# A change to a kernel

A Trainium2 kernel in raw Bass. Each change is traced through the code before it is run; then its result is given, and at the end why.

## The inputs

From the reference program:

~~~python
D_MODEL = 1024
BATCH = 1
SEQ = 256
DEPTH = 2
GRID_W = 64
CTX_LEN = 256
N_EVEN = (DEPTH + 1) // 2
N_ODD = DEPTH // 2
MIX_WIDTH = D_MODEL
DA_HEADS = 4
DA_DK = 64
DA_DV = 2 * DA_DK
MLA_HEADS = 4
MLA_NOPE = 128
MLA_ROPE = 64
MLA_V = 128
MLA_Q_LORA = 256
MLA_KV_LORA = 128
EV_IN = 3 * DA_HEADS * 2 * DA_DK + MLA_Q_LORA + MLA_KV_LORA + MLA_ROPE
NA_HEADS = 16
NA_DH = 64
NA_KH = 8
NA_KW = 16
D_FF = -(-8 * D_MODEL // (3 * 256)) * 256
ROPE_THETA = 10000.0
Q_BLOCK = 128
EPS = 1e-6
NEG_INF = -1e30
CHUNK = 64
PE_DIM = 256
M_HEADS = 4
M_DK = 256
M_DV = 256
M_QK = M_HEADS * M_DK
M_V = M_HEADS * M_DV
CONV_K = 4
R_HEADS = 4
R_DK = 256
R_DV = 512
R_QK = R_HEADS * R_DK
R_V = R_HEADS * R_DV
ROPE_BASE = 10000.0
D_FF_2 = 4 * D_MODEL
IN_SIZES = (M_QK, M_QK, M_V, M_V, M_HEADS, M_HEADS, R_QK, R_QK, R_V, R_V, D_MODEL, D_MODEL)
N_IN = M_QK * 2 + M_V * 2 + M_HEADS * 2 + R_QK * 2 + R_V * 2 + D_MODEL * 2
F_GATE_OFFSET = M_QK * 2 + M_V * 2 + M_HEADS
def setup_inputs(seed=0):
    out = dict(first_inputs(seed))
    for name, value in second_inputs(seed + 1).items():
        if name != "x":
            out[name + "_2"] = value
    return out
def setup_inputs(seed=0):
    import zlib
    import numpy as np
    out = dict(_drawn_inputs(seed))
    spreads = {}
    factors = {'da_q_g': 5.784,
     'da_k_g': 5.042,
     'da_lq1': 200.0,
     'da_lk1': 3.212,
     'da_lq2': 3.305,
     'mla_q_a_g': 8.0,
     'mla_kv_a_g': 5.48,
     'mla_q_g': 8.0,
     'mla_k_g': 8.0,
     'mla_kr_g': 8.0,
     'na_q_g': 8.0,
     'na_k_g': 8.0,
     'na_rpb': 5.832,
     'conv_b_2': 8.0,
     'm_norm_g_2': 3.234,
     'r_norm_g_2': 3.182,
     'b_ff2_2': 3.392,
     'norm3_g_2': 21.02,
     'b_ff1_2': 3.148}
    for name, (base, spread) in spreads.items():
        noise = np.random.default_rng([zlib.crc32(name.encode()), seed]).standard_normal(out[name].shape)
        drawn = base * np.exp(spread * noise) if base else spread * noise
        out[name] = __import__('jax').numpy.asarray(drawn.astype(out[name].dtype))
    for name, factor in factors.items():
        out[name] = (out[name] * factor).astype(out[name].dtype)
    return out
~~~

## The kernel

This version passes the check below. Parts that the changes do not touch are left out, as marked.

~~~python
from contextlib import ExitStack
import numpy as np
import concourse.bass as bass
from concourse import mybir
ALU = mybir.AluOpType
ACT = mybir.ActivationFunctionType
F32 = mybir.dt.float32
F32R = mybir.dt.float32r
AX_X = mybir.AxisListType.X
P = 128
D = 1024
KD = D // P
# ... lines 13 to 35 left out
HI_RING = 3
AHEAD = HI_RING - 1
# ... lines 38 to 44 left out
def spans(items):
    at, out = 0, {}
    for name, n in items:
        out[name] = (at, at + n)
        at += n
    return out, at
# ... lines 51 to 80 left out
class Event:
    def __init__(self, sem, name, plan):
        self.sem, self.name, self.plan, self.count = sem, name, plan, 0
    def now(self, *step, by=1):
        self.count += by
        self.plan[(self.name, step)] = self.count
        return self.sem, by
    def after(self, *step):
        return self.sem, self.plan.get((self.name, step), 1)
    def alias(self, *step):
        self.plan[(self.name, step)] = self.count
# ... lines 92 to 122 left out
def build_program(nc, plan, ins, out):
    x_d, ctx_d, chunks_d, cols_d, rows_d, tabs_d, modb_d, rel_d, brows_d, bgate_d, wgate_d, nrows_d, pT_d = ins
    ctx = ExitStack()
    with ctx:
        def sb(name, shape):
            return ctx.enter_context(nc.sbuf_tensor(name, shape, F32))
        def ev(name):
            return Event(ctx.enter_context(nc.semaphore(name)), name, plan)
# ... lines 131 to 137 left out
        def place(name, n, dt=F32, at=None):
            start = cursor[0] if at is None else at
            if at is None:
# ... lines 141 to 150 left out
        X = place("X", 4 * D)[0][:, :].rearrange("p (t d) -> p t d", t=4)
        xn_, xn_at = place("xn", 4 * D)
        xnr_, _ = place("xn_r", 4 * D, F32R, xn_at)
        G = place("G", 4096)[0]
        SCR = place("SCR", 2048)[0]
# ... lines 156 to 167 left out
        stat = place("stat", 216)[0]
# ... lines 169 to 187 left out
        xn = xn_[:, :].rearrange("p (t d) -> p t d", t=4)
# ... lines 189 to 191 left out
        v = {"z": z0, "y4": xn}
# ... lines 193 to 200 left out
        probs = {"da": free_a[:, 0:3072].rearrange("p (b i k) -> p b i k", b=3, i=2),
                 "mla": free_a[:, 0:2048].rearrange("p (b i k) -> p b i k", b=4, i=1),
                 "na": SCR[:, 0:2048].rearrange("p (b i k) -> p b i k", b=4, i=1)}
        mix4 = free_a[:, 3072:4096].rearrange("p (b k) -> p b k", b=2)
        probsT = {"da": SCR[:, 0:1024], "mla": free_a[:, 3072:4096], "na": X[:, 2, :]}
# ... lines 206 to 221 left out
        mv = free_a[:, 2048:4096].rearrange("p (t c) -> p t c", t=2)
        mo = free_b[:, 2048:4096].rearrange("p (t c) -> p t c", t=2)
        gm, gr = X[:, 2:4, :], xn[:, 2:4, :]
        hm = [xn[:, t, :] for t in range(2)]
# ... lines 226 to 228 left out
        merged = SCR[:, :].rearrange("p (t c) -> p t c", t=2)
# ... lines 230 to 233 left out
        tab_in, x_in, rel_in, wgate_in = ev("tab_in"), ev("x_in"), [ev("rel_in0"), ev("rel_in1")], ev("wgate_in")
# ... lines 235 to 240 left out
        vec_chain, act_chain = ev("vec_chain"), ev("act_chain")
# ... lines 242 to 247 left out
        cond_ready, mod_rows, mod_turned = ev("cond_ready"), ev("mod_rows"), ev("mod_turned")
# ... lines 249 to 268 left out
        def copy_plan():
# ... lines 270 to 274 left out
            for l, tiles in ((0, 4), (1, 4)):
                add(("mix", l), 8, tiles, parts(hT[4]), kind=("mod", 0))
# ... lines 277 to 303 left out
        def _(pe):
# ... lines 305 to 311 left out
            def take_raw(st, l):
                c = state["c"]
                state["c"] += 1
                plan.setdefault(("first chunk", st, l), c)
                pe.wait_ge(*w_in[c % RING].after(c))
                return c, ring[:, c % RING, :].rearrange("p (k n) -> p k n", k=KC)
            def take_chunk(st, l, k_tiles=KC):
                c = state["c"]
                state["c"] += 1
                plan.setdefault(("first chunk", st, l), c)
# ... lines 322 to 327 left out
            def ends(mm, c, st, l, j, g=0):
                mm.then_inc(*projected.now(st, l, j, g))
                plan[("last chunk", st, l, j)] = c
# ... lines 331 to 337 left out
            def project_tok(st, l, n, k_tiles, lhs, groups=1, freed=stored, n0=0, biased=False, need=None):
                for j in range(n0, n0 + n):
                    if biased:
                        plan[("bias", state["c"])] = state["b"]
                        state["b"] += 1
                    for kg in range(-(-k_tiles // KC)):
# ... lines 344 to 346 left out
                        for g in range(groups):
# ... lines 348 to 357 left out
                            elif g == groups - 1:
                                mm.then_inc(*projected.now(("chunk", c)))
                        used(c)
            def project_feat(st, l, n, rhs, groups=1, freed=stored, n0=0, need=None):
                for j in range(n0, n0 + n):
                    for kg in range(2):
# ... lines 364 to 366 left out
                        for g in range(groups):
# ... lines 368 to 379 left out
                            elif g == groups - 1:
                                mm.then_inc(*projected.now(("chunk", c)))
# ... lines 382 to 403 left out
            def norm(key, tiles):
                turn(key, KD, tiles, lambda b, t: xn[:, t, b * P:(b + 1) * P], ready=lambda t: normed.after(key, t))
                return copied(key)
# ... lines 407 to 455 left out
            def modulation(l, part):
                if l == 0:
                    pe.wait_ge(*cond_ready.after())
                cond = small[:, 0:16].rearrange("p (k c) -> p k c", c=2)
                def turn_rows(j):
                    if (l, j) == (0, 0):
                        pe.wait_ge(*tab_in.after())
                    pe.wait_ge(*mod_rows.after(l, j))
                    for s in range(4):
                        at = 8 * j + 2 * s
                        mm = pe.transpose(PS[:, 4, at:at + 2], SCR[0:2, (j % 4) * 512 + s * P:(j % 4) * 512 + s * P + P],
                                          ident[0:2, 0:2])
                    mm.then_inc(*mod_turned.now(l, j))
                j0 = sum(MOD_PARTS[l][:part])
                claim(4)
                for j in range(j0, j0 + MOD_PARTS[l][part]):
                    claim(j % 4)
                    for kg in range(2):
                        c, w = take_raw("mod", l)
                        for kt in range(4):
                            mm = pe.matmul(PS[0:2, j % 4, :], cond[:, 4 * kg + kt, :], w[:, kt, :],
                                           start=kg == 0 and kt == 0, stop=kg == 1 and kt == 3)
                        mm.then_inc(*projected.now("mod", l, j, kg))
                        used(c)
                    reader[j % 4] = mod_rows.after(l, j)
                    if j > j0:
                        turn_rows(j - 1)
                turn_rows(j)
                reader[4] = mod_stored.after(l, part)
# ... lines 485 to 492 left out
            def even_attention():
                gates(0)
                modulation(1, 0)
# ... lines 496 to 501 left out
                modulation(1, 1)
# ... lines 503 to 507 left out
                for st, first, k_tiles, width in (("uq", 0, 2, 384), ("ukv", 2, 1, 512)):
                    c, w = take_chunk(st, 0, 1)
                    for t in range(4):
                        pair = t % 2
                        claim(2 * pair, 2 * pair + 1)
                        for half in range(2):
                            for kt in range(k_tiles):
                                at = kt * 2 * width + half * width
                                mm = product(PS[:, 2 * pair + half, 0:width], tokens(cT)(first + kt, t),
                                             [a[:, 0, at:at + width] for a in w], kt == 0, kt == k_tiles - 1)
# ... lines 518 to 520 left out
                modulation(1, 2)
# ... lines 522 to 528 left out
                modulation(1, 3)
            def swiglu(l, tiles):
                g = tiles // 2
                need = norm(("ffn", l), tiles)
# ... lines 533 to 539 left out
            modulation(0, 0)
            need = norm(("mix", 0), 4)
            project_tok("ev_in", 0, 4, KD, tokens(hT[4]), 2, need=need)
            even_attention()
            turn("y0", KD, 4, lambda b, t: xn[:, t, b * P:(b + 1) * P], ready=lambda t: y_ready.after("ev", 0))
            project_tok("w_out", 0, 2, KD, tokens(hT[4]), 2, need=copied("y0"))
            swiglu(0, 4)
            need = norm(("mix", 1), 4)
# ... lines 548 to 558 left out
            def scores_pair(l, kind, h, qkT):
                b = 4 if kind == "m" else 4 + h % 2
                claim(b)
                for s in range(2):
                    cols = slice(0, 256) if s == 0 else slice(256, 384)
                    for j in range(2):
                        mm = pe.matmul(PS[:, b, cols], qkT[:, 8 + 2 * h + j, s * P:(s + 1) * P],
# ... lines 566 to 573 left out
            def values_pair(l, kind, h, val, dv):
                pe.wait_ge(*probs_ready.after(kind, l, h))
                pb = SCR[:, 384 * (h % 2):384 * (h % 2) + 384]
# ... lines 577 to 588 left out
            for l in range(2):
                lhs = tokens(hT[2])
                pe.wait_ge(*norm(("n1", l), 2)(1))
# ... lines 592 to 594 left out
                for gate in range(2):
                    for kt in range(KD):
                        at = (l * KD + kt) * 8 + 4 * gate
                        mm = product(PS[0:4, 4, gate * 256:gate * 256 + 256], (wgh[:, at:at + 4], wgl[:, at:at + 4]),
# ... lines 599 to 610 left out
                project_tok("mv", l, 2, KD, lhs, biased=True)
# ... lines 612 to 614 left out
                for h in range(R_H):
                    scores_pair(l, "m", h, mqkT)
                    project_tok("rv", l, 1, KD, lhs, n0=h, biased=True)
                    if h >= 1:
                        values_pair(l, "m", h - 1, mv, 256)
                project_tok("rg", l, 1, KD, lhs, biased=True)
                values_pair(l, "m", R_H - 1, mv, 256)
# ... lines 622 to 636 left out
                need = norm(("n2", l), 2)
                for part in range(2):
                    project_feat("ff1", l, 4, hT[2], freed=ff_acted, n0=4 * part, need=need)
                    need = None
                    for nb in range(2):
                        if part == 1:
                            plan[("bias", state["c"])] = state["b"]
                            state["b"] += 1
                        for kg in range(4):
# ... lines 646 to 658 left out
                            else:
                                mm.then_inc(*projected.now(("chunk", c)))
                            used(c)
                need = norm(("n3", l), 2)
                project_tok("pe_g", l, 2, KD, lhs, freed=tok_acted, need=need)
                pe.wait_ge(*pT_ready.after(l))
                c, w = take_chunk("w_pe", l, 2)
                for j in range(2):
                    claim(2 * j, 2 * j + 1)
                    for t in range(2):
                        for kt in range(2):
                            at = kt * 256 + t * P
                            mm = product(PS[:, 2 * j + t, :], [a[:, at:at + P] for a in pT2],
                                         [a[:, kt, j * 512:(j + 1) * 512] for a in w], kt == 0, kt == 1)
                    ends(mm, c, "w_pe", l, j)
                    reader[2 * j] = reader[2 * j + 1] = stored.after("w_pe", l, j, 0)
                used(c)
            plan["split chunks"] = split
        @block.sync
        def _(sp):
            def first(st, l):
                return plan.get(("first chunk", st, l), -9)
            sp.dma_start(colt[:, :], cols_d).then_inc(*cols_in.now(by=16))
            sp.dma_start(ring[:, 0, :], chunks_d[0]).then_inc(*w_in[0].now(0, by=16))
            sp.dma_start(tabt[:, :], tabs_d).then_inc(*tab_in.now(by=16))
            sp.dma_start(rowt[:, :], rows_d.partition_broadcast(P)).then_inc(*tab_in.now(by=16))
# ... lines 685 to 691 stand in the diff
                    sp.dma_start(bgate[:, :, :], bgate_d).then_inc(*wgate_in.now(by=16))
                if c >= RING:
                    sp.wait_ge(*projected.after("used", c - RING))
                if c == first("w_out", 1) + AHEAD:
                    for part in range(2):
                        if part == 0:
                            sp.wait_ge(*projected.after("od_kv", 1, 3, 1))
                        else:
                            sp.wait_ge(*turned.after("nak", 7))
                            sp.wait_ge(*copied_v.after("nak", 6))
                            sp.wait_ge(*copied_s.after("nak", 7))
                        heads = slice(part * 8, part * 8 + 8)
                        for t in range(TX):
                            for half in range(2):
                                row0 = NA_KH - 1 - (2 * t + half)
                                src = rel_d[:, heads, row0:row0 + NA_ROWS, :].rearrange("q h i c -> q h (i c)")
                                sp.dma_start(v["rel"][part][64 * half:64 * half + 64, t], src
                                             ).then_inc(*rel_in[part].now(by=16))
                for l in range(2):
                    if c == first("mqk", l) + RING:
                        sp.wait_ge(*(x_ready.after("ffn_out", 1) if l == 0 else x_ready.after("w_pe", 0)))
# ... lines 713 to 717 left out
                if ("bias", c - 2) in plan:
                    b = plan[("bias", c - 2)]
# ... lines 720 to 724 left out
            sp.dma_start(out, xn[:, 0:2, :]).then_inc(*out_done.now(by=16))
            sp.wait_ge(out_done.sem, out_done.count)
        @block.gpsimd
        def _(pool):
# ... lines 729 to 736 left out
            for c in plan["split chunks"]:
                if c == plan.get(("first chunk", "uq", 0)):
                    diagonals(0)
                if c == plan.get(("first chunk", "w_out", 1)):
# ... lines 741 to 745 left out
        def _(act):
            def link(ins, e=act_chain, *key):
                ins.then_inc(*e.now(*key))
                act.wait_ge(e.sem, e.count)
            chunks_left = list(plan["split chunks"])
            def split_to(c):
                while c is not None and chunks_left and chunks_left[0] <= c:
                    n = chunks_left.pop(0)
                    act.wait_ge(*w_in[n % RING].after(n))
                    if n >= HI_RING:
                        act.wait_ge(*projected.after("used", n - HI_RING))
                    act.activation(w_hi[:, n % HI_RING, :], ring[:, n % RING, :], ACT.Copy).then_inc(*hi_ready.now(n))
            def split_for(st, l, j):
                c = plan.get(("last chunk", st, l, j))
                split_to(c if c is None else c + AHEAD)
            def copy_turned(key):
                nb, tiles, width, dst, kind = copies[key]
                for b in range(nb):
                    src = PS[0:width, 4 + b % 4, 0:tiles * P]
                    if kind == "plain":
                        if b % 2:
                            act.wait_ge(*turned.after(key, b))
                            act.activation(dst(b), src, ACT.Copy).then_inc(*copied_s.now(key, b))
                    elif kind == "parts":
                        act.wait_ge(*turned.after(key, b))
                        act.activation(dst(b)[0], src, ACT.Copy).then_inc(*copied_s.now(key, b))
                    elif kind[0] == "gain":
                        act.wait_ge(*turned.after(key, b))
                        act.activation(dst(b)[0], src, ACT.Copy, scale=gain_of(key, b)).then_inc(*copied_s.now(key, b))
                    else:
                        act.wait_ge(*shifted.after(key, b))
                        act.activation(dst(b)[0], SCR[:, 512 * (b % 4):512 * (b % 4) + tiles * P],
                                       ACT.Copy).then_inc(*copied_s.now(key, b))
            def norm(key, tiles, st=None, l=None, j0=0):
                for half in range(2):
                    if st:
                        split_for(st, l, j0 + half)
                    for t in range(tiles):
                        if st:
# ... lines 785 to 798 stand in the diff
                link(act.activation(stat[:, 64:64 + n], stat[:, 0:n], ACT.Sqrt, bias=eps, scale=1.0 / d),
                     root_ready, key)
            def attend(ph):
                us = units[ph]
                probT = probsT[ph].rearrange("p (b k) -> p b k", b=2)
                def exps(u):
                    d = us[u]
                    s, _, _, slot = attention_banks(ph, u)
                    act.wait_ge(*max_ready.after(ph, u))
                    for i in range(len(d["scores"])):
                        k = 2 * (u % 4) + i
                        ins = act.activation(probs[ph][:, slot, i, 0:d["nk"]], PS[:, s + i, 0:d["nk"]], ACT.Exp,
                                             bias=stat[:, 192 + k:193 + k], scale=d["scale"],
                                             accum_out=stat[:, 200 + k:201 + k])
                    ins.then_inc(*exp_ready.now(ph, u))
                def copy_probs(u):
                    act.wait_ge(*probs_turned.after(ph, u))
                    act.activation(probT[:, u % 2, 0:us[u]["nk"]], PS[:, attention_banks(ph, u)[1], 0:us[u]["nk"]],
                                   ACT.Copy).then_inc(*probsT_ready.now(ph, u))
                exps(0)
                exps(1)
# ... lines 820 to 827 left out
                                   ACT.Copy).then_inc(*acted.now("gates", l, n))
            def modulation(l, j0, n):
                for j in range(j0, j0 + n):
                    act.wait_ge(*projected.after("mod", l, j, 1))
                    if j >= 4:
                        act.wait_ge(*mod_turned.after(l, j - 4))
                    act.activation(SCR[0:2, (j % 4) * 512:(j % 4) * 512 + 512], PS[0:2, j % 4, :],
                                   ACT.Copy).then_inc(*mod_rows.now(l, j))
            def swiglu(l, tiles):
                norm(("ffn", l), tiles, "w_out", l)
                for j in range(11):
                    for g in range(tiles // 2):
                        pair = (j * (tiles // 2) + g) % 2
                        split_for("ffn_in", l, j)
                        act.wait_ge(*projected.after("ffn_in", l, j, g))
                        if j * (tiles // 2) + g >= 2:
                            jj, gg = divmod(j * (tiles // 2) + g - 2, tiles // 2)
                            act.wait_ge(*stored.after("hidden", l, jj, gg))
                        act.activation(SCR[:, pair * 512:pair * 512 + 512], PS[:, 2 * pair, :],
                                       ACT.Silu).then_inc(*unit_acted.now("ffn_in", l, j, g))
            act.wait_ge(*cols_in.after())
# ... lines 849 to 859 stand in the diff
            modulation(1, 0, 3)
            copy_turned("daq")
            copy_turned("dak")
            attend("da")
            root("cq", 4, 256)
            root("ckv", 4, 128)
            modulation(1, 3, 2)
            root("kr", 4, 64)
            modulation(1, 5, 2)
            split_for("ukv", 0, 3)
            copy_turned("mlac")
            root("mlaq", 16, 192)
            modulation(1, 7, 2)
            root("mlak", 16, 128)
            modulation(1, 9, 1)
            copy_turned("qn")
            copy_turned("qr")
            copy_turned("kn")
            attend("mla")
            split_to(plan.get(("first chunk", "w_out", 0), -AHEAD) + AHEAD - 1)
            root("dao", 16, 128)
            modulation(1, 10, 2)
            copy_turned("y0")
            swiglu(0, 4)
            norm(("mix", 1), 4, "ffn_out", 0, 4)
            split_for("od_q", 1, 1)
            root("naq", 32, 64)
            split_for("od_kv", 1, 1)
            root("nak", 64, 64)
            split_for("od_kv", 1, 3)
            gates(1)
            copy_turned("naq")
            copy_turned("nak")
            attend("na")
            swiglu(1, 2)
            def in_place(st, l, n, buf, func, n0=0):
                for j in range(n0, n0 + n):
                    split_for(st, l, j)
# ... lines 898 to 900 left out
            for l in range(2):
                norm(("n1", l), 2, *(("ffn_out", 1) if l == 0 else ("w_pe", 0)))
                act.wait_ge(*gate_abs.after(l))
                link(act.activation(gt[:, 2, :], gt[:, 2, :], ACT.Exp, scale=-1.0))
                link(act.activation(gt[:, 2, :], gt[:, 2, :], ACT.Ln, bias=small[0:4, 60:61], scale=1.0), gate_act, l)
                def silu(j):
                    act.wait_ge(*qk_ready.after("mqk", l, j, 0))
                    act.activation(mqkT[:, 4 * j:4 * j + 4, :], mqkT[:, 4 * j:4 * j + 4, :],
                                   ACT.Silu).then_inc(*qk_ready_act.now("m", l, j))
                for j in range(4):
                    conv_in = conv_ins[j % 2]
                    split_for("mqk", l, j)
                    act.wait_ge(*projected.after("mqk", l, j, 0))
                    act.wait_ge(*(qk_ready.after("mqk", l, j - 2, 0) if j >= 2 else const_ready.after("pad", l)))
                    for s in range(4):
                        ins = act.activation(conv_in[:, s, 3:259],
                                             PS[:, 2 * (j % 2) + s // 2, (s % 2) * 256:(s % 2) * 256 + 256], ACT.Identity,
                                             bias=col("b_mqk")[:, l * 16 + j * 4 + s:l * 16 + j * 4 + s + 1])
                    link(ins, unit_acted, "mqk", l, j, 0)
                    for s in range(4):
                        ch = j * 4 + s
                        ins = act.activation(mqkT[:, ch, :], conv_in[:, s, 0:256], ACT.Identity,
                                             bias=col("conv_b")[:, l * 16 + ch:l * 16 + ch + 1],
                                             scale=col("conv_w")[:, l * 64 + ch:l * 64 + ch + 1])
# ... lines 925 to 930 stand in the diff
                act.activation(small[:, 24:32], PS[:, 5, 0:8], ACT.Copy).then_inc(*gate_cols.now(l))
                in_place("mo", l, 2, mo, ACT.Sigmoid)
                rope_in = SCR[:, 0:1024].rearrange("p (s t) -> p s t", s=4)
                for j in range(4):
                    split_for("rqk", l, j)
                    act.wait_ge(*projected.after("rqk", l, j, 0))
                    act.wait_ge(*(qk_ready.after("rqk", l, j - 1, 0) if j else qk_ready.after("mqk", l, 3, 0)))
                    for s in range(4):
                        ins = act.activation(rope_in[:, s, :],
                                             PS[:, 2 * (j % 2) + s // 2, (s % 2) * 256:(s % 2) * 256 + 256], ACT.Identity,
                                             bias=col("b_rqk")[:, l * 16 + j * 4 + s:l * 16 + j * 4 + s + 1])
                    ins.then_inc(*unit_acted.now("rqk", l, j, 0))
                def root_of(k):
                    act.wait_ge(*sums_ready.after(k, l))
                    view = stat[:, 128:144].rearrange("p (n s) -> p n s", s=2)
                    link(act.activation(stat[:, 144:152], view[:, :, 1], ACT.Sqrt, bias=eps, scale=1.0), root_ready, k, l)
                for h in range(R_H):
                    if h:
                        split_for("rv", l, h - 1)
                    act.wait_ge(*exp_arg.after(l, h))
                    e = SCR[:, 768 + 384 * (h % 2):1152 + 384 * (h % 2)]
# ... lines 952 to 957 left out
                copy_turned(("ym", l))
                root_of("hr")
                split_for("w_bm", l, 1)
                copy_turned(("yr", l))
                split_for("w_br", l, 1)
                copy_turned(("mg", l))
                norm(("n2", l), 2, "w_out2", l)
                for j in range(8):
                    pair = j % 2
                    split_for("ff1", l, j)
# ... lines 968 to 970 left out
                    for s in range(4):
                        ins = act.activation(SCR[:, 1024 * pair + 256 * s:1024 * pair + 256 * s + 256],
# ... lines 973 to 975 left out
                norm(("n3", l), 2, "ff2", l)
                for j in range(2):
                    split_for("pe_g", l, j)
# ... lines 979 to 981 left out
            norm("out", 2, "w_pe", 1)
        @block.vector
        def _(dve):
            def link(ins, e=vec_chain, *key):
                ins.then_inc(*e.now(*key))
                dve.wait_ge(e.sem, e.count)
            def copy_turned(key):
                nb, tiles, width, dst, kind = copies[key]
                def shift(b):
                    dve.wait_ge(*turned.after(key, b))
                    k, m = kind[1], modc[key[1]]
                    for i in range(tiles // 2):
                        at = 512 * (b % 4) + 256 * i
                        ins = dve.tensor_scalar(SCR[:, at:at + 256], PS[:, 4 + b % 4, 256 * i:256 * i + 256],
                                                m[:, (k + 1) * 8 + b, i:i + 1], m[:, k * 8 + b, i:i + 1],
                                                ALU.mult, ALU.add)
                    ins.then_inc(*shifted.now(key, b))
                for b in range(nb):
                    src = PS[0:width, 4 + b % 4, 0:tiles * P]
                    if kind == "plain":
                        if b % 2 == 0:
                            dve.wait_ge(*turned.after(key, b))
                            dve.tensor_copy(dst(b), src).then_inc(*copied_v.now(key, b))
                        continue
                    if kind[0] == "mod":
                        if b == 0:
                            shift(0)
                        if b + 1 < nb:
                            shift(b + 1)
                    dve.wait_ge(*copied_s.after(key, b))
                    hi, lo = dst(b)
                    if kind == "parts":
                        ins = dve.tensor_tensor(lo, src, hi.bitcast(F32), ALU.subtract)
                    elif kind[0] == "gain":
                        ins = dve.scalar_tensor_tensor(lo, src, gain_of(key, b), hi.bitcast(F32), ALU.mult, ALU.subtract)
                    else:
                        ins = dve.tensor_tensor(lo, SCR[:, 512 * (b % 4):512 * (b % 4) + tiles * P], hi.bitcast(F32),
                                                ALU.subtract)
                    ins.then_inc(*copied_v.now(key, b))
            def split(pair, src):
                link(dve.tensor_copy(pair[0], src))
                return dve.tensor_tensor(pair[1], src, pair[0].bitcast(F32), ALU.subtract)
            def norm(key, tiles):
                for t in range(tiles):
                    dve.wait_ge(*root_ready.after(key, t))
# ... lines 1027 to 1033 stand in the diff
                    a = a.unsqueeze(1)
                return a.to_broadcast(shape)
            def group_rms(key, x4, sq, gains):
                _, t, g, d = x4.shape
                n = t * g
                sq4 = sq[:, 0:n * d].rearrange("p (t g d) -> p t g d", t=t, g=g)
                link(dve.tensor_tensor(sq4, x4, x4, ALU.mult))
                link(dve.tensor_reduce(stat[:, 0:n], sq[:, 0:n * d].rearrange("p (n d) -> p n d", d=d), AX_X, ALU.add),
                     sums_ready, key)
                dve.wait_ge(*root_ready.after(key))
                link(dve.reciprocal(stat[:, 128:128 + n], stat[:, 64:64 + n]))
                r4 = stat[:, 128:128 + n].rearrange("p (t g) -> p t g", t=t).unsqueeze(3).to_broadcast([P, t, g, d])
                link(dve.tensor_tensor(x4, x4, r4, ALU.mult))
                for lo, hi, gain in gains:
                    part = x4[:, :, lo:hi, :]
                    link(dve.tensor_tensor(part, part, bc(gain, [P, t, hi - lo, d]), ALU.mult))
            def rope(x5, t, tmp):
                g = x5.shape[1]
                cos = bc(tab("cos").rearrange("p (t r j) -> p t r j", t=2, r=2)[:, t], [P, g, 2, 16])
                sin = bc(tab("sin").rearrange("p (t r j) -> p t r j", t=2, r=2)[:, t], [P, g, 2, 16])
                a, b, c, d = (tmp[:, i * g * 32:(i + 1) * g * 32].rearrange("p (g r j) -> p g r j", g=g, r=2)
# ... lines 1055 to 1064 left out
            def attend(ph):
                us = units[ph]
                def maxes(u):
# ... lines 1068 to 1075 left out
                    m = stat[:, 208:208 + n]
                    link(dve.tensor_reduce(m, PS[:, s:s + n, 0:d["nk"]], AX_X, ALU.max))
                    o = 192 + 2 * (u % 4)
                    link(dve.tensor_scalar(stat[:, o:o + n], m, -d["scale"], None, ALU.mult), max_ready, ph, u)
                def norms(u):
                    if ph == "mla":
                        return
                    o, r, nk = 200 + 2 * (u % 4), stat[:, 212 + u % 4:213 + u % 4], us[u]["nk"]
                    slot = attention_banks(ph, u)[3]
                    dve.wait_ge(*exp_ready.after(ph, u))
                    if ph == "na":
                        link(dve.reciprocal(r, stat[:, o:o + 1]))
                        dve.tensor_scalar(diag[:, u % 2, :], ident, r, None, ALU.mult).then_inc(*probs_ready.now(ph, u))
                        return
                    link(dve.reciprocal(r, stat[:, o + 1:o + 2]))
                    link(dve.scalar_tensor_tensor(r, stat[:, o:o + 1], neg_lam, r, ALU.mult, ALU.mult))
# ... lines 1092 to 1094 left out
                def outs(u):
# ... lines 1096 to 1101 left out
                    o, r = 200 + 2 * (u % 4), stat[:, 212 + u % 4:213 + u % 4]
                    dve.wait_ge(*exp_ready.after(ph, u))
                    link(dve.reciprocal(r, stat[:, o:o + 1]))
# ... lines 1105 to 1117 left out
            def modulation(l, part):
                if l == 0:
                    dve.wait_ge(*modb_in.after())
                j0 = sum(MOD_PARTS[l][:part])
                n = MOD_PARTS[l][part]
                dve.wait_ge(*mod_turned.after(l, j0 + n - 1))
                m = modc[l][:, 4 * j0:4 * (j0 + n), :]
                bias = mod_bias[:, l, 4 * j0:4 * (j0 + n)].unsqueeze(2).to_broadcast([P, 4 * n, 2])
                link(dve.tensor_tensor(m, PS[:, 4, 8 * j0:8 * (j0 + n)].rearrange("p (k c) -> p k c", c=2), bias, ALU.add),
                     mod_stored, l, part)
                if part + 1 < len(MOD_PARTS[l]):
                    return
                for kind, name in ((1, "mix_g"), (4, "ffn_g")):
                    m = modc[l][:, kind * 8:kind * 8 + 8, :]
                    g = col(name)[:, l * 8:l * 8 + 8].unsqueeze(2).to_broadcast([P, 8, 2])
                    link(dve.scalar_tensor_tensor(m, m, 1.0, g, ALU.add, ALU.mult),
                         *((mod_ready, l) if kind == 4 else (vec_chain,)))
            def gated_add(st, l, j, g, pair, gate_of, xs):
                tmp = SCR[:, 1024:2048].rearrange("p (t n) -> p t n", t=2)
# ... lines 1137 to 1144 left out
            def residual(st, l, n, groups, gates, n0=0):
                for j in range(n0, n0 + n):
                    for g in range(groups):
                        pair = (j * groups + g) % 2
                        cols = slice((j % 2) * 512, (j % 2) * 512 + 512)
                        dve.wait_ge(*projected.after(st, l, j, g))
                        gated_add(st, l, j, g, pair, [gates[g][:, cols]] * 2, X[:, 2 * g:2 * g + 2, cols])
# ... lines 1152 to 1158 left out
            def swiglu(l, tiles):
                g_n = tiles // 2
                norm(("ffn", l), tiles)
                n0 = 0
                for part, n in enumerate(FF_PARTS[l]):
                    for j in range(n0, n0 + n):
                        for g in range(g_n):
                            pair = (j * g_n + g) % 2
                            dve.wait_ge(*unit_acted.after("ffn_in", l, j, g))
                            s = SCR[:, pair * 512:pair * 512 + 512]
                            link(dve.tensor_tensor(s, s, PS[:, 2 * pair + 1, :], ALU.mult), stored, "ffn_in", l, j, g)
                            k = 2 * (j - n0)
                            split([a[:, k:k + 2, g * 256:(g + 1) * 256] for a in ffT[l]],
                                  s.rearrange("p (s t) -> p s t", s=2)).then_inc(*stored.now("hidden", l, j, g))
                    n0 += n
                    residual("ffn_out", l, 2, g_n, [gate(l, 5, g) for g in range(g_n)], 2 * part)
            def add_mask(part):
                dve.wait_ge(*rel_in[part].after())
                rel = v["rel"][part].rearrange("p t h (i c) -> p (t h i) c", i=NA_ROWS)
                link(dve.tensor_tensor(rel, rel, bc(tab("na_mask"), [P, rel.shape[1], GRID_W]), ALU.add))
            dve.memset(small[:, 60:61], 1.0)
            link(dve.memset(eps, EPS), const_ready)
            dve.wait_ge(*cols_in.after())
            dve.wait_ge(*tab_in.after())
            link(dve.tensor_tensor(SCR[:, 0:128], row("lq"), row("lk"), ALU.mult))
            link(dve.tensor_reduce(small[:, 18:20], SCR[:, 0:128].rearrange("p (a d) -> p a d", a=2), AX_X, ALU.add),
                 lam_logit)
# ... lines 1186 to 1193 stand in the diff
            group_rms("da", qk, squares, [(0, 8, row("da_q_g")), (8, 16, row("da_k_g"))])
            for t in range(TX):
                rope(halves(qk[:, t]), t, squares)
            link(dve.memset(small[:, 16:17], 0.0), pre_turn, "da")
            modulation(1, 0)
            copy_turned("daq")
            copy_turned("dak")
            attend("da")
            group_rms("cq", z0[:, :, 1536:1792].unsqueeze(2), squares, [(0, 1, row("mla_q_a_g"))])
            group_rms("ckv", z0[:, :, 1792:1920].unsqueeze(2), squares, [(0, 1, row("mla_kv_a_g"))])
            kr = z0[:, :, 1920:1984].unsqueeze(2)
            group_rms("kr", kr, squares, [(0, 1, row("mla_kr_g"))])
            for t in range(TX):
                rope(halves(kr[:, t]), t, squares)
            link(dve.memset(small[:, 16:17], 0.0), pre_turn, "mla_c")
            modulation(1, 1)
            copy_turned("mlac")
            copy_turned("mlakr")
            for st, dst, w in (("uq", q_l0, 384), ("ukv", v["kv"], 512)):
                for t in range(4):
                    dve.wait_ge(*projected.after(st, 0, t, 0))
# ... lines 1215 to 1224 left out
            modulation(1, 2)
            for k in ("qn", "qr", "kn"):
                copy_turned(k)
            attend("mla")
            dve.wait_ge(y_out.sem, y_out.count)
            yd = xn[:, :, 0:512].rearrange("p t (g d) -> p t g d", g=4)
            group_rms("dao", yd, squares, [(0, 4, row("da_out_g"))])
            link(dve.tensor_scalar(xn[:, :, 0:512], xn[:, :, 0:512], 1.0 - LAM_INIT, None, ALU.mult), y_ready, "ev", 0)
            modulation(1, 3)
            copy_turned("y0")
# ... lines 1235 to 1237 left out
            norm(("mix", 1), 4)
# ... lines 1239 to 1247 left out
            copy_turned("naq")
            copy_turned("nak")
# ... lines 1250 to 1266 left out
            def layer_norms(l, key, h_buf, width, gain, gate_buf):
                link(dve.memset(small[:, 16:17], 0.0), sums_ready, key, l)
                dve.wait_ge(*root_ready.after(key, l))
                link(dve.reciprocal(stat[:, 152:160], stat[:, 144:152]))
                for t in range(2):
                    for h in range(R_H):
                        i = t * R_H + h
                        s = h_buf[t][:, h * width:(h + 1) * width]
                        ins = dve.tensor_scalar(s, s, stat[:, 128 + 2 * i:129 + 2 * i], stat[:, 152 + i:153 + i],
# ... lines 1276 to 1288 left out
            for l in range(2):
                norm(("n1", l), 2)
# ... lines 1291 to 1316 left out
                biased("mv", l, 2, wide(mv))
                biased("mo", l, 2, wide(mo))
                cosT, sinT = (bc(tab(n), [P, 2, 256]) for n in ("cosT", "sinT"))
                rope_in = SCR[:, 0:1024].rearrange("p (h s t) -> p h s t", h=2, s=2)
                tmp = SCR[:, 1024:2048].rearrange("p (a h t) -> p a h t", a=2, h=2)
# ... lines 1322 to 1336 left out
                def head_stats(key, h, h_buf, width):
                    for t in range(2):
                        i = t * R_H + h
                        link(dve.bn_stats(stat[:, 160 + 6 * t:166 + 6 * t], h_buf[t][:, h * width:(h + 1) * width]))
                        link(dve.bn_aggr(stat[:, 128 + 2 * i:130 + 2 * i], stat[:, 160 + 6 * t:166 + 6 * t]))
# ... lines 1342 to 1359 left out
                def arg(h):
                    dve.wait_ge(*u_bc.after(l, h))
                    e = SCR[:, 768 + 384 * (h % 2):1152 + 384 * (h % 2)]
# ... lines 1363 to 1366 left out
                for h in range(R_H):
# ... lines 1368 to 1370 left out
                    link(dve.scalar_tensor_tensor(SCR[:, 384 * (h % 2):384 * (h % 2) + 384], PS[:, 4, 0:384],
                                                  QK_SCALE, SCR[:, 768 + 384 * (h % 2):1152 + 384 * (h % 2)],
# ... lines 1373 to 1380 left out
                for h in range(R_H):
                    dve.wait_ge(*scored.after("r", l, h))
                    link(dve.scalar_tensor_tensor(SCR[:, 384 * (h % 2):384 * (h % 2) + 384], PS[:, 4 + h % 2, 0:384],
# ... lines 1384 to 1392 left out
                copy_turned(("ym", l))
                layer_norms(l, "hr", hr, 512, G[:, 1024:3072], rg)
                for j in range(2):
# ... lines 1396 to 1398 left out
                    cols = slice(j * 512, (j + 1) * 512)
                    dve.tensor_tensor(merged[:, :, cols], pair_view(j), gm[:, :, cols],
                                      ALU.mult).then_inc(*stored.now("w_bm", l, j, 0))
                copy_turned(("yr", l))
                for j in range(2):
                    dve.wait_ge(*projected.after("w_br", l, j, 0))
                    cols = slice(j * 512, (j + 1) * 512)
                    link(dve.tensor_tensor(gr[:, :, cols], pair_view(j), gr[:, :, cols], ALU.mult))
                    link(dve.tensor_tensor(merged[:, :, cols], merged[:, :, cols], gr[:, :, cols], ALU.add),
                         stored, "w_br", l, j, 0)
                copy_turned(("mg", l))
                for j in range(2):
                    dve.wait_ge(*projected.after("w_out2", l, j, 0))
                    xs = X[:, 0:2, j * 512:(j + 1) * 512]
# ... lines 1413 to 1416 left out
                norm(("n2", l), 2)
                for j in range(8):
                    dve.wait_ge(*ff_acted.after("ff1", l, j, 0))
                    s = SCR[:, 1024 * (j % 2):1024 * (j % 2) + 1024]
# ... lines 1421 to 1424 left out
                t2 = SCR[:, 1024:2048].rearrange("p (t n) -> p t n", t=2)
                for j in range(2):
                    biased("ff2", l, 1, lambda j: t2, j, 4)
                    dve.wait_ge(stored.sem, stored.count)
                    xs = X[:, 0:2, j * 512:(j + 1) * 512]
# ... lines 1430 to 1433 left out
                norm(("n3", l), 2)
                for j in range(2):
                    dve.wait_ge(*projected.after("w_pe", l, j, 0))
                    cols = slice(j * 512, (j + 1) * 512)
                    gated_add("w_pe", l, j, 0, j, [gm[:, t, cols] for t in range(2)], X[:, 0:2, cols])
            norm("out", 2)
            dve.wait_ge(normed.sem, normed.count)
            link(dve.tensor_tensor(xn[:, 0:2, :], xn[:, 0:2, :], bc(G[:, 3072:4096], [P, 2, D]), ALU.mult),
# ... lines 1442 to 1458 left out
def lay_out(i):
# ... lines 1460 to 1487 left out
    cols = [np.stack([i["c"][0], i["c_ctx"]]).reshape(2, KD, P).transpose(2, 1, 0).reshape(P, -1)]
    cols += [feature_cols(i[k]) for k in ("norm_mix_g", "norm_ffn_g", "norm1_g_2", "norm2_g_2", "norm3_g_2")]
    b_in = i["b_in_2"]
    cols += [feature_cols(b_in[:, 0:2048]), feature_cols(b_in[:, 4104:6152]), feature_cols(i["conv_w_2"]),
# ... lines 1492 to 1501 left out
    arrays = [tiles(i["x"]), tiles(i["ctx"]), np.concatenate(chunks), np.concatenate(cols, 1),
# ... lines 1503 to 1506 left out
NAMES = ["x", "ctx", "chunks", "cols", "rows", "tabs", "modb", "rel", "brows", "bgate", "wgate", "nrows", "pT"]
def kernel(**inputs):
# ... lines 1509 to 1511 left out
    plan = {}
    for _ in range(2):
# ... lines 1514 to 1516 left out
        build_program(nc, plan, ins, out.rearrange("b (t p) d -> p (b t) d", p=P))
    r = run_bass_kernel_spmd(nc, [{n + "_in": a for n, a in zip(NAMES, arrays)}], core_ids=[0])
    return r.results[0]["out"]
~~~

## The check

Each version is built for the chip and then run in the instruction-level simulator with its race detector on. The run must end, and the outputs must be finite and agree with the reference within bounds. A version can fail by a data race, a semaphore race, a deadlock, NaN or inf, wrong values, a read of memory that it has not written, or a refusal by the build. The simulator fills memory that was never written with NaN and refuses most reads of bytes that still belong to an earlier tile. The race detector takes semaphore waits and drains, with what follows from them, as order. Queue order serves between TensorE's matmuls and transposes, except in the row-tile case below; on another engine it does not order a compute instruction's write after an earlier compute instruction's read, whatever the distance. It also counts as data races, when nothing orders them, two engines on one PSUM bank and 32-partition quadrant, reads included; two matmuls from different row tiles of one tiling mode into one bank and quadrant; and two Pool instructions in which different Q7 cores both read or both write the same 16 partitions, the cores being counted from each operand's start partition. A wait on an engine's compute instruction covers its earlier compute instructions. Most reads of SBUF or PSUM bytes last written under another tensor's name are refused, padding included.

## Change 1, to the kernel above

~~~diff
--- before.py
+++ after.py
@@ -685,7 +685,7 @@
             sp.dma_start(mod_bias, modb_d).then_inc(*modb_in.now(by=16))
             n_bias = 0
             for c in range(1, n_chunks):
-                if c == 4:
+                if c == 8:
                     sp.dma_start(X[:, 0:2, :], x_d).then_inc(*x_in.now(by=16))
                     sp.dma_start(X[:, 2:4, :], ctx_d).then_inc(*x_in.now(by=16))
                     sp.dma_start(wgate[:, :], wgate_d).then_inc(*wgate_in.now(by=16))
@@ -785,14 +785,15 @@
                             act.wait_ge(*x_ready.after(st, l, j0 + half, t // 2, t % 2))
                         cols = slice(512 * half, 512 * half + 512)
                         at = 12 * half + t
-                        link(act.activation(SCR[:, 0:512], X[:, t, cols], ACT.Square, accum_out=stat[:, at:at + 1]))
+                        junk = xn[:, t, cols] if key == ("mix", 0) else SCR[:, 0:512]
+                        link(act.activation(junk, X[:, t, cols], ACT.Square, accum_out=stat[:, at:at + 1]))
                         if half == 1:
                             link(act.activation(stat[:, 4 + t:5 + t], stat[:, 12 + t:13 + t], ACT.Sqrt,
                                                 bias=stat[:, 16 + t:17 + t], scale=1.0 / D), root_ready, key, t)
                     if half == 0:
                         link(act.activation(stat[:, 16:16 + tiles], stat[:, 0:tiles], ACT.Identity, bias=eps,
                                             scale=1.0 / D))
-                if key != "out":
+                if key not in ("out", ("mix", 0)):
                     copy_turned(key)
             def root(key, n, d):
                 act.wait_ge(*sums_ready.after(key))
@@ -849,11 +850,13 @@
             act.activation(small[:, 0:16], col("cond"), ACT.Silu).then_inc(*cond_ready.now())
             act.wait_ge(*lam_logit.after())
             act.activation(small[:, 20:22], small[:, 18:20], ACT.Exp).then_inc(*lam_exp.now())
-            modulation(0, 0, 12)
+            modulation(0, 0, 9)
             act.wait_ge(*const_ready.after())
-            split_to(plan.get(("first chunk", "ev_in", 0), -AHEAD) + AHEAD - 1)
             act.wait_ge(*x_in.after())
             norm(("mix", 0), 4)
+            modulation(0, 9, 3)
+            split_to(plan.get(("first chunk", "ev_in", 0), -AHEAD) + AHEAD - 1)
+            copy_turned(("mix", 0))
             split_for("ev_in", 0, 3)
             gates(0)
             root("da", 64, 64)
@@ -925,6 +928,7 @@
                     ins.then_inc(*tap_ready.now(l, j))
                     if j:
                         silu(j - 1)
+                split_for("mv", l, 0)
                 silu(3)
                 act.wait_ge(*gate_turned.after(l))
                 act.activation(small[:, 32:40], PS[:, 5, 8:16], ACT.Exp, scale=-1.0)
@@ -1027,7 +1031,7 @@
                     link(dve.reciprocal(stat[:, 8 + t:9 + t], stat[:, 4 + t:5 + t]))
                     dve.tensor_scalar(xn[:, t, :], X[:, t, :], stat[:, 8 + t:9 + t], None,
                                       ALU.mult).then_inc(*normed.now(key, t))
-                if key != "out":
+                if key not in ("out", ("mix", 0)):
                     copy_turned(key)
             def bc(a, shape):
                 while len(a.shape) < len(shape):
@@ -1186,8 +1190,9 @@
             dve.wait_ge(*lam_exp.after())
             link(dve.tensor_tensor(small[:, 22:23], small[:, 21:22], small[:, 20:21], ALU.subtract))
             link(dve.tensor_scalar(neg_lam, small[:, 22:23], -LAM_INIT, None, ALU.add))
+            norm(("mix", 0), 4)
             modulation(0, 0)
-            norm(("mix", 0), 4)
+            copy_turned(("mix", 0))
             store("ev_in", 0, 4, 2, lambda j, g: z0[:, 2 * g:2 * g + 2, j * 512:min(j * 512 + 512, EV_IN)])
             dve.wait_ge(stored.sem, stored.count)
             qk = z0[:, :, 0:1024].rearrange("p t (g d) -> p t g d", d=64)
~~~

### Trace

1. The diff, in order.
 - Sync: the two X loads, `wgate` and the neighbouring `bgate` load move from trip `c == 4` to `c == 8` (semaphores `x_in`, `wgate_in`).
 - ScalarE `norm`: for `("mix", 0)` the Square output goes to `xn[:, t, cols]` instead of `SCR[:, 0:512]`; the trailing `copy_turned` is skipped for that key.
 - ScalarE start: `modulation(0, 0, 12)` becomes 9 units, then `x_in`, `norm`, 3 units, `split_to`, `copy_turned`.
 - ScalarE, in the `for l in range(2)` loop with mqk: `split_for("mv", l, 0)` is added before `silu(3)` (`w_hi`, `hi_ready`).
 - VectorE `norm` skips `copy_turned` for the same key.
 - VectorE start: `norm` comes before `modulation(0, 0)`, then an explicit `copy_turned` (`xn`, bank 4, `SCR`).

2. Sync. The PE modulation takes two chunks per j, so l = 0 occupies chunks 0 to 23. Can X at trip 8 be waited for by something that trip 8 needs? Before trip 8 the queue has waited at most on `projected.after("used", 7 - RING)`, a chunk of j at most 3. The PE reaches those with `mod_rows` of still lower units, which ScalarE produces among its first nine. ScalarE waits on `x_in` only after unit 8. Later chunks 16 and 17 for unit 8 need older chunks used, again below unit 9. `x_in.now(by=16)` still runs twice, and `x_in.after()` still means 32. No cycle. The gate loads keep their own semaphore.

3. ScalarE units 0 to 8, by hand. Unit 0 waits `projected("mod",0,0,1)` and writes SCR rows 0:2, columns 0:512. Unit 4 waits `mod_turned(0,0)` before reusing slot 0. Unit 8 waits `mod_turned(0,4)`; the PE does `turn_rows(4)` within j = 5, which needs `mod_rows(4)` only. The first write to SCR follows VectorE's `lq*lk` work through `lam_logit`. All closes.

4. The PE meanwhile. For j = 9 it claims bank 1, reader `mod_rows(5)`, runs chunks 18 and 19, then `turn_rows(8)`. For j = 10 it claims bank 2, runs chunks 20 and 21, then `turn_rows(9)` waits on `mod_rows(0,9)`. It stops there until ScalarE has finished the norm. Does the norm need the PE? ScalarE's norm needs `const_ready`, `x_in` and its own `act_chain`. VectorE's norm needs `root_ready`. Neither needs the PE, so ScalarE goes on to unit 9, which waits `mod_turned(0,5)`, already past. Unit 11 waits `mod_turned(0,7)`, past as well. The PE then resumes and ends the 12 units.

5. Junk in `xn`. At half 0, t = 0 Square writes `xn[:, 0, 0:512]`; at half 1, t = 0 it writes `xn[:, 0, 512:1024]`; the last is `xn[:, 3, 512:1024]`. The eight targets are disjoint, and 512 fp32 elements match the input. VectorE writes `xn[:, t, :]` later: can it race with the junk? VectorE waits `root_ready.after(key, t)`, incremented by the Sqrt issued after Square of half 1 for t was waited on by `link`. Half 0 of t is earlier still. While VectorE writes row 0, ScalarE writes row 1. Ordered. ScalarE's own accumulators at `stat` 0..3 and 12..15 are unchanged, and each consumer sits behind a `link`.

6. Why SCR had to be left: units 5 to 8 may still be read there by PE transposes, slot 0 holding unit 8. With the junk in `xn` no norm instruction touches SCR, so those rows survive. Names: the write and the VectorE rewrite are both under `xn`; the PE reads `xn` in `norm` after `normed`. Nothing reads the junk. No printed startup line uses `xn` or `xn_r` before this.

7. VectorE order. After `neg_lam`, `norm` waits `root_ready` for t = 0..3 and reads X. X came by DMA; ScalarE waited on `x_in` before the Square that leads to `root_ready`, so the order is carried on. Then `modulation(0, 0)` waits `modb_in` and `mod_turned`. ScalarE had 12 units in one part, and the single `modulation(0, 0)` on the PE fits `MOD_PARTS[0]` being one part of 12, so the wait is on `mod_turned(0, 11)`. The PE has by then finished every read of SCR rows and every write to bank 4.

8. Bank 4. The PE's `turn` for `("mix", 0)` starts in bank 4, whose reader is `mod_stored.after(0, 0)`. VectorE signals that after its norm, with no wait on `turned` in between. Would the removed `copy_turned` inside VectorE's norm have blocked it? Had it stayed there, `shift(0)` would wait on `turned`, which needs `mod_stored`, behind it on the same engine. The key exclusion removes exactly that on VectorE. On ScalarE the exclusion likewise puts units 9 to 11 before the copies. Both engines call `copy_turned(("mix", 0))` once, so `shifted`, `copied_s` and `copied_v` pair up.

9. SCR in that copy. `shift(0)` writes `SCR[:, 0:512]`. Earlier users are the PE reads and ScalarE writes of modulation rows, all covered by `mod_turned(0, 11)` since TensorE completes in program order. Slots 1 to 3 hold units 9, 10, 11 and are covered too. ScalarE reads after `shifted`. `modc` is written behind `link`, so the scalar operands in `shift` are complete. Reuse at b = 4 follows the same `copied_s` and bank claims inside the unchanged routine.

10. The moved `split_to`. The first "ev_in" chunk is 24 and AHEAD is 2, so chunks 24 and 25 are split. They need the sync queue to be past `used` of 24 − RING and 25 − RING, modulation chunks for any ring of at least two. The PE finishes all of them once rows 9 and 10 exist, which ScalarE has written. No loop. The chunk order of `hi_ready` is unchanged.

11. `split_for("mv", l, 0)`. An mv unit takes two chunks, call them m and m+1; the call splits through m+1+2 = m+3. After `split_for("mqk", l, 3)` the splitter already stood at m+1, so m+2 and m+3 are new. They wait on `used` of m−1 and m. So ScalarE now waits for the PE's first mv chunk before `silu(3)`. Does the PE need `silu(3)` or something later on ScalarE before m? The mqk bank readers are released by `unit_acted`, issued before this point. `scores_pair`, the reader of the activated mqkT, comes after `project_tok("mv", ...)`. The gate turning lies in left-out lines. In the passing order ScalarE waits `gate_turned` before splitting m+2, so the PE must turn the gates before it needs m+2; as mv is one call, that is before m. `gate_act` is already given. Whether a left-out PE or VectorE line before m waits on `silu(3)` or `gate_cols` is not visible.

12. Supply for m+3: the sync queue needs `used` of m+3−RING, and bias rows for m at trip m+2, whose printed condition is `("bias", c - 2) in plan`; its waits are left out. The bias rows for m+2 come at trip m+4, beyond what is needed. `w_hi` slot reuse keeps the `used` wait for n − 3. The GpSimd loop follows the same chunk list. `silu(3)` still waits for `qk_ready` and runs before the first score. Nothing printed closes a cycle.

13. Weighing. No printed line gives a race, a lost wait or a bad operand. The riskiest new access is the junk write into `xn`, closed by `dve.wait_ge(*root_ready.after(key, t))`. The riskiest wait is the split ahead of `silu(3)`, closed as far as shown by the scores coming after mv on the PE. The remaining doubt is a cycle through the left-out lines there. The forecast is that the version passes.

Verdict before the run: it passes the check (chance of passing: 86 in 100).

### Result

The version passed the check.

## Why change 1 passed

A near version failed with a data race:

~~~text
RaceCondition: Single-core race (core 0)
WRITE(SCR_60) without proper synchronization with prior op WRITE(SCR_60) which is Activation instruction #11, but this WRITE is only synchronized with Activation instructions through #9.
Prior Instruction I-16180 : ACT Activation wait:S[mod_turned]>=5 out=[dt.float32@SCR_60_set:[[2048, 2], [1, 512]]] in=[dt.float32@PS_set:[[4096, 2], [1, 512]], 0, 1, 0] func=ActivationFunctionType.Copy  update:S[mod_rows]++1
[cut]
~~~

From that version to this one:

~~~diff
--- before.py
+++ after.py
@@ -786,5 +786,6 @@
                         cols = slice(512 * half, 512 * half + 512)
                         at = 12 * half + t
-                        link(act.activation(SCR[:, 0:512], X[:, t, cols], ACT.Square, accum_out=stat[:, at:at + 1]))
+                        junk = xn[:, t, cols] if key == ("mix", 0) else SCR[:, 0:512]
+                        link(act.activation(junk, X[:, t, cols], ACT.Square, accum_out=stat[:, at:at + 1]))
                         if half == 1:
                             link(act.activation(stat[:, 4 + t:5 + t], stat[:, 12 + t:13 + t], ACT.Sqrt,
~~~

The easiest place to break is ScalarE's `norm(("mix", 0), 4)`, now run between `modulation(0, 0, 9)` and `modulation(0, 9, 3)`. Unit j = 8 writes `SCR[0:2, 0:512]`, slot `(j % 4) * 512`. The near version then sent Square to `SCR[:, 0:512]`, the same columns.

The message fits. With `cond_ready` as Activation #1 and `lam_exp` as #2, units 0 to 8 are #3 to #11. The prior write is #11, with `wait:S[mod_turned]>=5`, which is unit 8's wait on unit 4. ScalarE's order reaches only #9, unit 6. Unit 8 waits on `projected.after("mod", l, j, 1)`, and TensorE runs `turn_rows(6)`, which needs `mod_rows` of unit 6, before that. The overwriting instruction is not printed. The one line that differs is Square's output, and a later Square sits behind a `link` wait that covers #11, so it is the first Square.

The rule, from the check, is that queue order on ScalarE does not order these writes. PE's transpose of unit 8's rows was also not ordered before Square (not run as a separate report).

Here `junk = xn[:, t, cols] if key == ("mix", 0) else SCR[:, 0:512]` keeps Square out of SCR. The eight targets are disjoint, and VectorE writes each `xn` row only after `dve.wait_ge(*root_ready.after(key, t))`, behind the linked Squares.

On a chip. No chip run of this version is shown, and a pass in the simulator leaves that open.

The trace in hindsight. The forecast was right. Steps 5 and 6 decided it: the junk moves to `xn`, and the modulation rows stay in SCR. Step 6 saw only the transposes' pending reads; the reported pair is write after write on ScalarE.

Step 6 is false in "units 5 to 8 may still be read there": `projected.after("mod", l, j, 1)` for unit 8 follows `turn_rows(6)` on TensorE, so only units 7 and 8 can be pending. The conclusion survives, as slot 0 holds unit 8.

Step 11 rested partly on left-out lines before the mv chunks. The result settles that doubt for the simulator: splitting ahead of `silu(3)` closes no cycle there.

To carry over. When a ScalarE pass with a throwaway output is moved between producers of staged rows, check its scratch columns against the last rows written by the same engine as well as the other engine's pending reads, since queue order does not order those writes for the race detector.
